# A change to a kernel

A Trainium2 kernel in raw Bass. Each change is traced through the code before it is run; then its result is given, and at the end why.

## The inputs

From the reference program:

~~~python
D_MODEL = 1024
BATCH = 1
SEQ = 256
DEPTH = 2
N_META = 16
EPS = 1e-6
GATE_CLAMP = 1.0 - 1e-6
CONV_DIM = D_MODEL // 2
CONV_K = 31
MLA_HEADS = D_MODEL // 128
Q_RANK = D_MODEL // 4
KV_RANK = D_MODEL // 8
NOPE_DIM = 64
ROPE_DIM = 32
V_DIM = 64
QK_DIM = NOPE_DIM + ROPE_DIM
ROPE_BASE = 10000.0
Q_BLOCK = 128
HGRN_HEADS = D_MODEL // 256
HGRN_DK = 128
HGRN_DV = (D_MODEL // 2) // HGRN_HEADS
HGRN_CHUNK = 64
D_FF = 4 * D_MODEL
N_BRANCH = 3
SPLIT_SIZES = (
    2 * CONV_DIM,
    Q_RANK,
    KV_RANK,
    ROPE_DIM,
    HGRN_HEADS * HGRN_DK,
    HGRN_HEADS * HGRN_DK,
    HGRN_HEADS * HGRN_DV,
    HGRN_HEADS * HGRN_DV,
    N_BRANCH * D_MODEL,
)
SPLIT_POINTS = tuple(int(s) for s in np.cumsum(SPLIT_SIZES)[:-1])
N_IN = int(sum(SPLIT_SIZES))
DEEPNORM_ALPHA = (2.0 * DEPTH) ** 0.25
DEEPNORM_BETA = (8.0 * DEPTH) ** -0.25
LN_EPS = 1e-5
N_ATTN_HEADS = 8
REL_BUCKETS = 32
REL_MAX_DIST = 2048
A_HEADS = 8
A_HEAD_DIM = D_MODEL // 16
A_BLOCK = 128
def setup_inputs(seed=0):
    out = dict(first_inputs(seed))
    for name, value in second_inputs(seed + 1).items():
        if name != "x":
            out[name + "_2"] = value
    return out
def setup_inputs(seed=0):
    import zlib
    import numpy as np
    out = dict(_drawn_inputs(seed))
    spreads = {}
    factors = {'conv_ln_b': 4.386,
     'q_a_norm_g': 3.512,
     'q_norm_g': 3.492,
     'k_norm_g': 3.84,
     'rel_bias_2': 4.632,
     'ab_conv_2': 2.825,
     'ab_head_norm_2': 34.105,
     'c_gate_b_2': 8.0,
     'c_cmp_pos_2': 4.663,
     'moe_br_g_2': 7.07,
     'moe_br_e_2': 26.068}
    for name, (base, spread) in spreads.items():
        noise = np.random.default_rng([zlib.crc32(name.encode()), seed]).standard_normal(out[name].shape)
        drawn = base * np.exp(spread * noise) if base else spread * noise
        out[name] = jnp.asarray(drawn.astype(out[name].dtype))
    for name, factor in factors.items():
        out[name] = (out[name] * factor).astype(out[name].dtype)
    return out
~~~

## The kernel

This version passes the check below. Parts that the changes do not touch are left out, as marked.

~~~python
from contextlib import ExitStack
import numpy as np
import concourse.bass as bass
from concourse import mybir
F32 = mybir.dt.float32
F32R = mybir.dt.float32r
I32 = mybir.dt.int32
ALU = mybir.AluOpType
ACT = mybir.ActivationFunctionType
AX = mybir.AxisListType
D = 1024
KT = D // 128
# ... lines 13 to 15 left out
T = SEQ + N_META
TOK1 = [(0, 128), (128, 128), (256, T - 256)]
TP = 288
# ... lines 19 to 21 left out
HEADS = 8
NOPE, ROPE, QK, VD = 64, 32, 96, 64
H4 = 4
SB = 32
# ... lines 26 to 58 left out
def weight_stream(i):
    out = []
    for l in range(DEPTH):
        w = i["w_in"][l]
        at = np.cumsum([0, 1024, 256, 128, 32, 512, 512, 512, 512, 3072])
# ... lines 64 to 69 left out
        r[:, NOPE:QK] = rope
# ... lines 71 to 73 left out
        uq = i["w_uq"][l].reshape(2, 128, HEADS, QK).transpose(2, 1, 0, 3)
        out += [padded(uq.reshape(2, 4, 128, 2 * QK).transpose(0, 2, 1, 3).reshape(2, 128, 8 * QK))]
# ... lines 76 to 97 left out
    return np.concatenate(out, axis=0)
# ... lines 99 to 102 left out
    return np.concatenate(out, axis=0)
def layout(widths):
    at, out = 0, {}
# ... lines 106 to 109 left out
PARAMS, NPAR = layout(
    [(f"{n}{l}", c) for l in range(DEPTH) for n, c in (
        ("norm1", 8), ("convw", 4 * CONV_K), ("convb", 4), ("clng", 4), ("clnb", 4), ("qa", 2), ("kva", 1),
        ("qn", 1), ("kn", 1), ("lb", 4), ("hn", 4), ("norm2", 8),
        ("lng0_", 8), ("lnb0_", 8), ("lng1_", 8), ("lnb1_", 8), ("router", KT * 20), ("rbias", 20))]
    + [("ibias", 1), ("fbias", 1), ("abconv", 8 * 4), ("abhead", 4), ("wif", KT * 8),
# ... lines 116 to 122 stand in the diff
    def put(name, a):
        at, n = PARAMS[name]
        a = np.asarray(a, np.float32)
        a = a.reshape(a.shape[0], -1)
        out[: a.shape[0], at : at + n] = a
    col = lambda v: np.asarray(v).reshape(-1, 128).T
    turns = [None, None]
    for l in range(DEPTH):
        put(f"norm1{l}", col(i["norm1_g"][l]))
        put(f"convw{l}", i["conv_w"][l].reshape(CONV_K, 4, 128).transpose(2, 1, 0))
        put(f"convb{l}", col(i["conv_b"][l]))
        put(f"clng{l}", col(i["conv_ln_g"][l]))
        put(f"clnb{l}", col(i["conv_ln_b"][l]))
        put(f"qa{l}", col(i["q_a_norm_g"][l]))
        put(f"kva{l}", col(i["kv_a_norm_g"][l]))
        for c, name in enumerate(("q", "k")):
            g = np.asarray(i[f"{name}_norm_g"][l], np.float32)
            put(f"{name}n{l}", np.concatenate([g[:NOPE], np.ones(ROPE)])[:, None])
            turns[c] = g[NOPE:], np.roll(g[NOPE:], ROPE // 2)
        put(f"lb{l}", col(i["hgrn_lb_logits"][l]))
        put(f"hn{l}", col(i["hgrn_norm_g"][l]))
        put(f"norm2{l}", col(i["norm2_g"][l]))
        for j in range(2):
            put(f"lng{j}_{l}", col(i["ln_g_2"][l, j]))
            put(f"lnb{j}_{l}", col(i["ln_b_2"][l, j]))
        r = np.concatenate([i["moe_wr_g_2"][l], i["moe_wr_e_2"][l].transpose(1, 0, 2).reshape(D, 16)], axis=1)
        put(f"router{l}", r.reshape(KT, 128, 20).transpose(1, 0, 2))
        put(f"rbias{l}", np.concatenate([i["moe_br_g_2"][l], i["moe_br_e_2"][l].reshape(-1)])[None])
        at = PARAMS[f"rbias{l}"][0]
        out[NOPE:QK, at : at + 4] = np.stack([turns[0][0], turns[0][1], turns[1][0], turns[1][1]], axis=1)
    put("ibias", i["ab_gate_b_2"][0, :4][:, None])
    put("fbias", i["ab_gate_b_2"][0, 4:][:, None])
    put("abconv", i["ab_conv_2"][0].reshape(4, 8, 128).transpose(2, 1, 0))
    put("abhead", col(i["ab_head_norm_2"][0]))
    put("wif", i["ab_w_in_2"][0][:, 3584:3592].reshape(KT, 128, 8).transpose(1, 0, 2))
    put("pos", i["c_cmp_pos_2"][0].transpose(2, 0, 1))
    put("wcg", i["c_w_in_2"][0][:, 2560:2584].reshape(KT, 128, 24).transpose(1, 0, 2))
    put("cgbias", i["c_gate_b_2"][0][None])
    put("rel", i["rel_bias_2"])
    return out
def constants():
    out = np.zeros((128, NCONST), np.float32)
    def put(name, a, row=0):
        at, n = CONSTS[name]
        out[row : row + a.shape[0], at : at + n] = a.reshape(a.shape[0], -1)
    p = np.arange(128)
    put("ident", np.eye(128))
    put("flip", np.eye(128)[::-1])
    put("ones", np.ones((128, 128)))
    put("causal", np.where(np.arange(528)[None] - 256 <= p[:, None], 0.0, NEG))
    d = p[:, None] + 128 - np.arange(256)[None]
    n = ((d <= 128).astype(int) + (d % 4 == 0) + (d % 16 == 0)) * (d >= 0)
    put("logcount", np.where(n > 0, np.log(np.maximum(n, 1)), NEG))
    s, t = (p % SB)[:, None], np.arange(SB)[None]
    inside = [(s // 8 == t // 8) & (s <= t)] + [(s // (2 * n) == t // (2 * n)) & (s // n < t // n) for n in (8, 16)]
    put("blocks", np.concatenate(inside, axis=1).astype(float))
# ... lines 179 to 181 left out
    put("cos", np.concatenate([np.cos(ang)] * 2), NOPE)
    put("sin", np.concatenate([-np.sin(ang), np.sin(ang)]), NOPE)
    n = np.maximum(255 - np.arange(384), 0)
# ... lines 185 to 191 stand in the diff
class Lane:
    def __init__(self, eng, step):
        self.eng, self.step, self.count = eng, step, {}
    def __call__(self, ins, sem=None):
        sem = sem or self.step
# ... lines 197 to 199 left out
class Splits:
    def __init__(self):
        self.chunks, self.marks, self.known = [], {}, ()
        self.first, self.routed = {}, {}
        self.slot, self.turn, self.before, self.last = [], [], [], {}
        self.by_pool = []
    def place(self, routed):
# ... lines 207 to 212 left out
        before = self.last.get(slot)
        self.slot.append(slot)
        self.before.append(before)
        self.turn.append(1 if before is None else self.turn[before] + 1)
# ... lines 217 to 223 left out
class Follower:
# ... lines 225 to 227 left out
    def __call__(self, mark):
        while not self.paused and self.next < min(self.splits.limit(mark), self.ceilings[0]):
            self.one()
    def one(self):
        self.split(self.next, self.splits.chunks[self.next])
        self.next += 1
    def to(self, n):
        while self.next < n:
            self.one()
class Banks:
    def __init__(self, psum, full, free):
        self.psum, self.full, self.free = psum, full, free
        self.next, self.uses, self.of, self.held = 0, [0] * 8, {}, set()
    def hold(self, key, bank):
        self.of[key] = (bank, self.uses[bank])
        self.uses[bank] += 1
        self.held.add(bank)
    def take(self, pe, key, bank=None):
        while bank is None and self.next in self.held:
# ... lines 247 to 251 left out
        assert key not in self.of, key
        self.of[key] = (bank, n)
# ... lines 254 to 256 left out
    def tile(self, key):
        return self.psum[:, self.of[key][0], :]
# ... lines 259 to 269 left out
def build_program(nc, stream, params, consts, x_in, out, scratch):
    n_chunks = stream.shape[0] // 128
    with ExitStack() as ctx:
# ... lines 273 to 275 left out
        def sem(name):
            if name not in sems:
                sems[name] = ctx.enter_context(nc.semaphore(name))
            return sems[name]
# ... lines 280 to 286 left out
        RS = sb("RS", TP)
        MU = sb("MU", TP)
        psum = ctx.enter_context(nc.psum_tensor("psum", [128, 8, 512], F32))
# ... lines 290 to 302 left out
        with ExitStack() as parts:
# ... lines 304 to 308 left out
            for l in range(DEPTH):
                width = T - first_column(l)
                row = -(-width // 64) * 64
                with ExitStack() as phase:
                    for tile, name, n in ((F1_HI, "F1_HI", FH), (F1_LO, "F1_LO", FH), (FN_HI, "FN_HI", KT), (FN_LO, "FN_LO", KT)):
                        tile.append(sb(f"{name}{l}", n, row, dtype=F32R, stack=phase)[:, :, :width])
                    F1.append(sb(f"F1{l}", 4, width, stack=phase))
                    assert 2 * (KT + FH) * row + 4 * width <= size
# ... lines 317 to 336 left out
        def at_region(*shape):
            n = int(np.prod(shape))
            v = region[:, used[0] : used[0] + n]
            used[0] += n
            assert used[0] <= region.shape[1], (used[0], region.shape)
            if len(shape) == 2:
                return v.rearrange("p (a b) -> p a b", a=shape[0])
            if len(shape) == 3:
                return v.rearrange("p (a b c) -> p a b c", a=shape[0], b=shape[1])
            return v
        HC = at_region(4, T + CONV_K - 1)
        CO = at_region(4, T)
        HB = at_region(4, TP)
        HK = at_region(4, TP)
# ... lines 351 to 357 stand in the diff
        KR = at_region(T)
        work = used[0]
        LV = [at_region(4, TP) for _ in range(5)]
        LV += [SQ[:, 4 * TP * j : 4 * TP * j + 4 * TP].rearrange("p (h t) -> p h t", h=4) for j in range(2)]
        HAT = at_region(3, 4, TP)
        NEAR = at_region(3, 4, SB)
# ... lines 364 to 379 left out
            return v[:, :, :, :n], v[:, :, :, n:]
        used[0] = work
        QH = at_region(HEADS, T)
        KH = at_region(HEADS, T)
# ... lines 384 to 389 stand in the diff
        AQ = at_region(KT, 256)
        AK = at_region(KT, 256)
        AV = at_region(2, 512)
        BV = at_region(2, 512)
        BIN = at_region(8, 259)
        BC = at_region(8, 256)
        SBO = at_region(4, 256)
        YAB = at_region(KT, 256)
        ROWS = SQ[:, :2048].rearrange("p (r t) -> p r t", r=8)
        COLS = at_region(16)
        P = [GATES[1][:, :, :].rearrange("p k t -> p (k t)")[:, 512 * j : 512 * j + 512].rearrange("p (i t) -> p i t", i=2) for j in range(4)]
        P += [MIX[:, :, :].rearrange("p k t -> p (k t)")[:, 512 * j : 512 * j + 512].rearrange("p (i t) -> p i t", i=2) for j in range(2)]
        PT = [at_region(384) for _ in range(4)]
# ... lines 403 to 408 left out
        KC = at_region(30)
        VC = at_region(2, 128)
        CG = at_region(2, 24)
        BLK = [b.rearrange("p (i n) -> p i n", i=32) for b in (at_region(960), MIX[:, :, :].rearrange("p k t -> p (k t)")[:, 1024:1984])]
        CHID = BC
        def par(name, rows=128):
            at, n = PARAMS[name]
            return PAR[:rows, at : at + n]
        def cst(name, lo=0, n=None, rows=128):
            at, w = CONSTS[name]
            return CST[:rows, at + lo : at + lo + (w if n is None else n)]
# ... lines 420 to 425 stand in the diff
        arrived = [sem(f"weights_arrived{s}") for s in range(ROUTED_RING)]
        w_used, split_hi, split_lo, split_pool, split_used = (sem(n) for n in ("weights_used", "split_hi", "split_lo", "split_pool", "split_used"))
        splits = Splits()
# ... lines 429 to 434 left out
        def _(pe):
# ... lines 436 to 439 left out
            def mm(dst, w, x, start=True, stop=True, done=None):
                if isinstance(w, tuple):
                    mm(dst, w[0], x[0], start, False)
                    mm(dst, w[0], x[1], False, False)
                    mm(dst, w[1], x[0], False, stop, done)
                    return
                ins = nc.tensor.matmul(dst, w, x, start=start, stop=stop, skip_group_check=True)
                if done is not None:
                    ins.then_inc(done, 1)
                    filled(done)
                elif state["release"]:
                    ins.then_inc(state["release"].pop(0), 1)
            def turn(dst, src, k, done=None):
                ins = nc.tensor.transpose(dst, src, ident(k))
                if done is not None:
                    ins.then_inc(done, 1)
                    filled(done)
            def columns(w, lo, n):
                return tuple(p[:, lo : lo + n] for p in w) if isinstance(w, tuple) else w[:, lo : lo + n]
            def chunk(split=False, routed=None, by_pool=False):
# ... lines 460 to 470 left out
                pe.wait_ge(arrived[splits.slot[n]], 16 * splits.turn[n])
# ... lines 472 to 485 left out
            def tokens(key, x, tiles):
                dsts = [take(*key, i) for i in range(len(tiles))]
                for c in range(4):
                    w = chunk(isinstance(x(0, 0, 128), tuple))
                    splits.marks[(*key, "chunks")] = (len(splits.chunks), state["n"])
                    for i, (lo, n) in enumerate(tiles):
# ... lines 492 to 513 left out
            def start():
                dst, done = take("bucket_bias")
                mm(dst[:HEADS, :384], PAR[:BUCKETS, PARAMS["rel"][0] : PARAMS["rel"][0] + HEADS], BUCKET[:BUCKETS, :], done=done)
                for l in range(DEPTH):
                    dst, done = take("router_offset", l)
                    mm(dst[:, :20], ones(1, 128), par(f"rbias{l}", 1), True, False)
                    for k in range(KT):
                        shift = par(f"lnb0_{l}")[:, k : k + 1].to_broadcast([128, 128])
# ... lines 522 to 524 left out
            def bias():
                pe.wait_ge(sem("hankel"), 16)
                for g in range(4):
                    dst, done = take("bias", g)
                    mm(dst[:, :], cst("flip"), SQ[:, 512 * g : 512 * g + 512], done=done)
# ... lines 530 to 544 left out
            def hgrn_rows(l):
                for j in range(4):
                    banks.await_read(pe, ("hi", l, j))
                for i, (lo, n) in enumerate(TOK1):
                    dst, done = take("hi_rows", l, i)
                    for j in range(4):
                        turn(dst[:n, 128 * j : 128 * j + 128], HB[:, j, lo : lo + n], 128, done if j == 3 else None)
# ... lines 552 to 570 left out
            def hgrn_far(l):
                ready = lambda j: pe.wait_ge(sem("level_ready"), NS * l + j + 1)
                both, both_done = take("far", l, 2)
                ready(0)
                for a in range(2):
                    for h in range(4):
                        at = 256 + 128 * a + SB * h
                        mm(both[:, at : at + SB], LV[0][:, h, 128 * a : 128 * a + 128], LV[0][:, h, 256:TP])
                dst, done = take("far", l, 0)
                ready(1)
                for h in range(4):
                    mm(dst[:, 128 * h : 128 * h + 128], LV[1][:, h, 0:128], LV[1][:, h, 128:256], done=done if h == 3 else None)
                dst, done = take("far", l, 1)
                ready(2)
                for a in range(2):
                    for h in range(4):
                        lo, at = 128 * a, 256 * a + 64 * h
# ... lines 588 to 607 stand in the diff
                for i in range(3):
                    banks.await_read(pe, ("far", l, i))
                pe.wait_ge(sem("near_placed"), 3 * l + 3)
                banks.await_read(pe, ("hi_rows", l, 2))
                for h in range(4):
                    dst, done = take("ho", l, h)
                    for s, (lo, k) in enumerate(TOK1):
                        mm(dst[:, lo:TP], HV[:k, s, 128 * h : 128 * h + 128], HAT[:k, s, h, lo:TP], s == 0, s == 2, done if s == 2 else None)
            def row_sums(key, x, rows, heads, lo=0, hi=None):
                if lo == 0:
# ... lines 618 to 627 stand in the diff
            def hgrn_spread(l):
                pe.wait_ge(sem("row_roots"), 3 * l + 1)
                for h in range(4):
                    spread(("hgrn_root", l, h), h, 128, 4, HR)
# ... lines 632 to 636 left out
            def mla_q(l):
                pe.wait_ge(sem("latents"), 2 * l + 1)
                for g in range(2):
                    w = chunk()
                    for h in range(4):
                        dst, done = take("q", l, 4 * g + h)
                        for k in range(2):
                            mm(dst[:QK, :T], w[:, 192 * h + 96 * k : 192 * h + 96 * k + 96], CQ[:, k, :], k == 0, k == 1, done if k else None)
                state["release"] += [state["held"]]
                state["held"] = None
            def mla_kv(l):
# ... lines 648 to 652 left out
                for i, (lo, n) in enumerate(TOK1):
                    dst, done = take("v", l, i)
                    mm(dst[:n, :], CKV[:, lo : lo + n], w[:, 512:1024], done=done)
            def head_sums(l, which, lo):
                if lo == 0:
                    pe.wait_ge(sem("head_squares"), 2 * l + which + 1)
                row_sums(("head_var", l, which), lambda h: SQ[:QK, T * h : T * h + T], QK, HEADS, lo, lo + 4)
            def key_spread(l, lo):
                if lo == 0:
                    pe.wait_ge(sem("row_roots"), 3 * l + 2)
                for h in range(lo, lo + 4):
                    spread(("head_root", l, h), h, QK, HEADS, MU)
            def query_roots(l):
# ... lines 666 to 672 stand in the diff
                    dst, done = take("att", l, h, i)
                    mm(dst[:n, : lo + n], QH[:QK, h, lo : lo + n], KH[:QK, h, : lo + n], done=done)
            def att_turn(l, h):
                pe.wait_ge(sem("att_probs"), HEADS * l + h + 1)
                dst, done = take("att_turned", l, h)
                base = (0, T, T + T - 128)
                for i, (lo, n) in enumerate(TOK1):
                    for s in range(i + 1):
                        k = TOK1[s][1]
                        turn(dst[:k, base[s] + lo - 128 * s : base[s] + lo - 128 * s + n], P2[h % 3][:n, i, 128 * s : 128 * s + k], n,
                             done if (i, s) == (2, 2) else None)
            def att_values(l, p):
# ... lines 685 to 693 stand in the diff
                at = first_column(l)
                parts = lambda k: (FN_HI[l][:, k, :], FN_LO[l][:, k, :])
                tiles = [(take("mix_out", l, m), x, till(name, KT * l)) for m, x, name in ((0, lambda k: MIX[:, k, at:], "mixed"), (1, parts, "mix_split"))]
                w, kept = [], None
                for lo, hi in ((0, KT - 2), (KT - 2, KT)):
                    for m, ((dst, done), x, ready) in enumerate(tiles):
# ... lines 700 to 724 left out
            def ab_in():
                for i, name in enumerate(("aq", "ak")):
# ... lines 727 to 742 left out
            def gate_rows():
                pe.wait_ge(sem("gate_rows"), 1)
                dst, done = take("gate_cols")
                for i in range(2):
                    for a in range(2):
                        turn(dst[:, 8 * i + 4 * a : 8 * i + 4 * a + 4], ROWS[:4, 1 + a, 128 * i : 128 * i + 128], 4,
                             done if (i, a) == (1, 1) else None)
            def a_scores(h):
# ... lines 751 to 753 left out
                rows = slice(64 * (h % 2), 64 * (h % 2) + 64)
                for i in range(2):
                    dst, done = take("a", h, i)
                    mm(dst[:, : 128 * i + 128], AQ[rows, h // 2, 128 * i : 128 * i + 128], AK[rows, h // 2, : 128 * i + 128], done=done)
            def turn_probs(key, ready, count, p):
                pe.wait_ge(sem(ready), count)
                dst, done = take(*key)
                for i, s, b in ((0, 0, 0), (1, 0, 128), (1, 1, 256)):
                    turn(dst[:, b : b + 128], p[:, i, 128 * s : 128 * s + 128], 128, done if s else None)
            def a_turn(h):
                turn_probs(("a_turned", h), "a_probs", h + 1, P[h % 2])
            def a_values(p):
                dst, done = take("a_pv", p)
                for h in (2 * p, 2 * p + 1):
                    banks.await_read(pe, ("a_turned", h))
                    row = dst[64 * (h % 2) : 64 * (h % 2) + 64, :]
                    mm(row[:, 0:256], AV[:, 0, 64 * h : 64 * h + 64], PT[h % 2][:, 0:256], True, False)
                    mm(row[:, 128:256], AV[:, 1, 64 * h : 64 * h + 64], PT[h % 2][:, 256:384], False, True, done if h % 2 else None)
            def b_scores(h):
                if h == 0:
                    pe.wait_ge(sem("bqk_ready"), 1)
                for i in range(2):
                    dst, done = take("b_row", h, i)
                    mm(dst[:, :256], ident(4)[:, h : h + 1].to_broadcast([4, 128]), ROWS[:4, 0, :], done=done)
# ... lines 778 to 830 left out
                pe.wait_ge(sem("before"), l + 1)
                dst, done = take("iota", l, bank=3)
                mm(dst[:, :128], ones(128, 128), BEF[:, :], done=done)
            def router(l):
                pe.wait_ge(sem("logits"), l + 1)
                for i in range(2):
                    dst, done = take("router", l, i, bank=i)
                    turn(dst[:, :20], LOGITS[:, 128 * i : 128 * i + 128], 20, done)
# ... lines 839 to 913 left out
            def rows(l, part, e, c):
# ... lines 915 to 936 left out
            def scatter(l, s):
                for m in range(KT):
                    if m % 4 == 0:
                        banks.await_read(pe, ("moe", l, "rows", s, m // 4))
# ... lines 941 to 1049 left out
        SCALE_MLA = QK ** -0.5
# ... lines 1051 to 1054 left out
        def _(act):
            lane = Lane(act, sem("scalar_step"))
            def split(s, n):
                act.wait_ge(arrived[splits.slot[n]], 16 * splits.turn[n])
# ... lines 1059 to 1070 left out
            def evacuate(key, dst, n=T, f=ACT.Copy, rows=128, **kw):
                fn_free(dst, wait_bank(*key)[:rows, :n], f, key, **kw)
            def root(key, dst, n, count, rows=128, eps=0):
                evacuate(key, dst, n, ACT.Sqrt, rows, scale=1.0 / count, bias=cst("eps", eps, 1, rows))
            def ready_root():
                fn(RS[:1, T : T + 1], cst("eps", 0, 1, 1), ACT.Sqrt)
# ... lines 1077 to 1087 left out
            def norm(r):
# ... lines 1089 to 1099 left out
                root(("norm", r), RS[:, :T], T, D)
# ... lines 1101 to 1112 left out
            def hgrn_in(l):
# ... lines 1114 to 1119 left out
                for j in range(4):
                    evacuate(("hi", l, j), HB[:, j, :T], f=ACT.Silu)
            def hgrn_rows(l):
                for i, (_, n) in enumerate(TOK1):
                    evacuate(("hi_rows", l, i), HV[:n, i, :], 512, rows=n)
            def mla_in(l):
# ... lines 1126 to 1132 left out
                fn_free(KR[NOPE:QK, :], wait_bank("rope", l)[NOPE:QK, :T], ACT.Copy, ("rope", l))
# ... lines 1134 to 1152 left out
            def conv_var(l):
                root(("conv_var", l), CONV_ROOT, T, 512)
# ... lines 1155 to 1159 left out
            def hgrn_log(l):
                act.wait_ge(sem("clamped"), l + 1)
                fn(HB[:, :, :T], HB[:, :, :T], ACT.Ln, sem("logs"), scale=-1.0, bias=1.0)
            def hgrn_exps(l, j):
                act.wait_ge(sem("level_args"), NS * l + j + 1)
                x = LV[j][:, :, : (TP if j in (0, 4, 5, 6) else 256)]
                if j == NS - 1:
                    fn(HB[:, :, :], x, ACT.Exp, scale=-1.0)
                fn(x, x, ACT.Exp, sem("level_exps"))
            def hgrn_far(l):
                rows = lambda src, n: src.rearrange("p (h t) -> p h t", h=4)
                fn_free(HAT[:, 0, :, 128:256], rows(wait_bank("far", l, 0)[:, :], 128), ACT.Copy, ("far", l, 0))
                src = wait_bank("far", l, 1)
                for a in range(2):
                    dst, part = HAT[:64, a, :, 128 * a + 64 : 128 * a + 128], rows(src[:64, 256 * a : 256 * a + 256], 64)
# ... lines 1175 to 1179 left out
                for a in range(2):
                    fn(HAT[:, a, :, 256:TP], rows(src[:, 256 + 128 * a : 384 + 128 * a], SB), ACT.Copy)
                for a in range(2):
                    for r in (0, 64):
                        lo = 128 * a + r + SB
                        dst, part = HAT[r : r + SB, a, :, lo : lo + SB], rows(src[r : r + SB, 128 * a : 128 * a + 128], SB)
# ... lines 1186 to 1189 left out
            def hgrn_place(l, a):
                banks.await_read(act, ("near", l, a))
                n = 4 if a < 2 else 1
                for r in range(n):
                    lo, at = 128 * a + SB * r, slice(SB * r, SB * r + SB)
                    fn(HAT[at, a, :, lo : lo + SB], NEAR[at, a, :, :], ACT.Copy, sem("near_placed") if r == n - 1 else None)
            def hgrn_values(l):
                for h in range(4):
                    evacuate(("ho", l, h), HO[:, h, :T])
# ... lines 1199 to 1205 stand in the diff
            def mla_q(l):
                for h in range(HEADS):
                    evacuate(("q", l, h), QH[:QK, h, :], rows=QK)
            def mla_kv(l):
                for h in range(HEADS):
                    evacuate(("k", l, h), KH[:NOPE, h, :], rows=NOPE)
                for i, (_, n) in enumerate(TOK1):
                    evacuate(("v", l, i), MV[:n, i, :], 512, rows=n)
            def head_squares(l, which):
                src = (QH, KH)[which][:QK, :, :].rearrange("p h t -> p (h t)")
                if which:
                    wait_bank("head_var", l, 0)
                fn(SQ[:QK, : HEADS * T], src, ACT.Square, sem("head_squares"))
            def key_rows(l):
                fn(KH[NOPE:QK, :, :], bc(KR[NOPE:QK, None, :], [ROPE, HEADS, T]), ACT.Copy)
            def turned_key_rows(l):
                act.wait_ge(sem("key_turned"), l + 1)
                fn(KH[NOPE:QK, :, :], bc(MU[NOPE:QK, None, :T], [ROPE, HEADS, T]), ACT.Copy, sem("keys_turned"))
# ... lines 1224 to 1231 stand in the diff
                for i, (lo, n) in enumerate(TOK1):
                    p = P2[h % 3][:n, i, : lo + n]
                    fn(p, p, ACT.Exp, sem("att_exps"), scale=QUERY_SCALE[:n, i, h : h + 1], bias=SM[:n, s + 4 + i : s + 5 + i], accum_out=SM[:n, s + 8 + i : s + 9 + i])
# ... lines 1235 to 1315 left out
            def b_root(g):
                root(("b_var", g), AQ[:, 2 * g : 2 * g + 2, :].rearrange("p h t -> p (h t)"), 512, 128, eps=1)
            def layer_norm(r):
# ... lines 1319 to 1322 left out
                root(("ln_var", r), RS[:, :256], 256, D, eps=1)
# ... lines 1324 to 1340 left out
            def moe_lead(l):
# ... lines 1342 to 1357 left out
                for k in range(KT):
# ... lines 1359 to 1365 left out
                    if k == 1:
                        evacuate(("gates_turned", l), GATT[:4, :], 256, rows=4)
# ... lines 1368 to 1379 left out
            def rows(l, part, e, c):
# ... lines 1381 to 1386 left out
            def rows_down(l, e, c):
                if (e % GROUP, c) == (GROUP - 1, 3):
                    abreast(l, "rows_down", e, c)
                    s = e // GROUP - 1
                    for h in range(2):
                        src = wait_bank("moe", l, "rows", s, h)[:, :].rearrange("p (c n) -> p c n", c=4)
# ... lines 1393 to 1456 left out
        def _(dve):
# ... lines 1458 to 1503 left out
            def bounds():
                dve.wait_ge(sem("lower_bound_exps"), 1)
                tt(ST[:, 16:20], ST[:, 8:12], ST[:, 12:16], ALU.add)
                lane(nc.vector.reciprocal(ST[:, 16:20], ST[:, 16:20]))
# ... lines 1508 to 1519 left out
            def bias():
                for g in range(4):
                    src = wait_bank("bias", g)[:, :].rearrange("p (h c) -> p h c", h=2)
                    mask = bc(cst("causal", 128, 256)[:, None, :], [128, 2, 256])
                    count = bc(cst("logcount")[:, None, :], [128, 2, 256])
                    tt(BIAS_C[:, 2 * g : 2 * g + 2, :], src, mask, ALU.add)
                    free(nc.vector.tensor_tensor(BIAS_A[:, 2 * g : 2 * g + 2, :], src, count, ALU.add), "bias", g)
            def weighted(r, k):
                at = first_column(r // 2) if r % 2 else 0
                g = par(f"norm{1 + r % 2}{r // 2}")[:, k : k + 1]
                stt(WEIGHTED[:, k, at:], XT[:, k, at:], g, bc(cst("ones", 0, 1), [128, T - at]), ALU.mult, ALU.mult, sem("weighted"))
            def norm(r):
# ... lines 1532 to 1536 left out
                reciprocal_root(("norm", r), RS[:, :T])
                g = par(f"norm{1 + r % 2}{r // 2}")
                for k in range(KT):
                    stt(HN[:, k, :], XT[:, k, :], g[:, k : k + 1], RS[:, :T], ALU.mult, ALU.mult, sem("normed"))
# ... lines 1541 to 1551 left out
            def conv_taps(l):
# ... lines 1553 to 1557 left out
                def glu(j):
                    src = wait_bank("conv_a", l, j)
                    banks.await_read(dve, ("conv_g", l, j))
                    if j == 0:
                        tt(MIX[:, 0, :], MIX[:, 0, :], RS[:, :T], ALU.mult)
# ... lines 1563 to 1585 left out
            def conv_norm(l):
                mean(("conv_mean", l), MU[:, :T], T, 512)
                tt(CO[:, :, :], CO[:, :, :], bc(MU[:, None, :T], [128, 4, T]), ALU.subtract, sem("conv_centered"))
# ... lines 1589 to 1605 left out
            def hgrn_scaled(l):
# ... lines 1607 to 1610 left out
                if l:
                    lane(nc.vector.memset(HB[:, :, T:TP], 0.0))
            def hgrn_log(l):
                wait_bank("hi_rows", l, 2)
                ts(HB[:, :, :T], HK[:, :, :T], CLAMP, None, ALU.min, done=sem("clamped"))
            def hgrn_sum(l):
                dve.wait_ge(sem("logs"), l + 1)
                one = bc(cst("ones", 0, 1), [128, TP])
                for j in range(4):
                    lane(nc.vector.tensor_tensor_scan(HB[:, j, :], one, HB[:, j, :], 0.0, ALU.mult, ALU.add))
            def hgrn_spans(l):
                for a in range(2):
                    lane(nc.vector.memset(HAT[:, a, :, 128 * a : 128 * a + 128], 0.0))
                for j, n in enumerate(SPANS):
                    (early, late), (to_early, to_late) = halves(HB, n), halves(LV[j], n)
# ... lines 1626 to 1628 left out
                b, x = (v[:, :, :].rearrange("p h (g x) -> p (h g) x", x=8) for v in (HB, LV[NS - 1]))
                tt(x, b, bc(b[:, :, 4:5], list(b.shape)), ALU.subtract, sem("level_args"))
            def hgrn_scale(l, j):
# ... lines 1632 to 1634 left out
                if j == NS - 1:
                    tt(HB[:, :, :], HB[:, :, :], HK[:, :, :], ALU.mult)
                    tt(LV[j][:, :, :], LV[j][:, :, :], HQ[:, :, :], ALU.mult, sem("level_ready"))
                    return
                (early, late), (k, _), (_, q) = (halves(v, SPANS[j]) for v in (LV[j], HK, HQ))
                tt(late, late, q, ALU.mult)
                tt(early, early, k, ALU.mult, sem("level_ready"))
            def hgrn_near(l, a):
                src = wait_bank("near", l, a)
                n = 128 if a < 2 else SB
                for v in range(3):
                    mask = bc(cst("blocks", SB * v, SB, n).bitcast(I32)[:, None, :], [n, 4, SB])
                    part = src[:n, 128 * v : 128 * v + 128].rearrange("p (h t) -> p h t", h=4)
                    ins = nc.vector.copy_predicated(NEAR[:n, a, :, :], mask, part)
                    if v == 2:
                        free(ins, "near", l, a)
                    else:
# ... lines 1652 to 1658 stand in the diff
                    free(nc.vector.tensor_tensor(HO[:, h, :T], src[:, :T], HO[:, h, :T], ALU.mult), "hgrn_root", l, h)
                    stt(HO[:, h, :T], HO[:, h, :T], par(f"hn{l}")[:, h : h + 1], HG[:, h, :], ALU.mult, ALU.mult, sem("hgrn_done"))
            def mla_norm(l):
                reciprocal_root(("cq_var", l), RS[:, :T])
                for k in range(2):
                    stt(CQ[:, k, :], CQ[:, k, :], par(f"qa{l}")[:, k : k + 1], RS[:, :T], ALU.mult, ALU.mult, sem("latents") if k else None)
                reciprocal_root(("ckv_var", l), MU[:, :T])
                stt(CKV[:, :], CKV[:, :], par(f"kva{l}"), MU[:, :T], ALU.mult, ALU.mult, sem("latents"))
            def turn_gain(l, which, shuffled):
                at = PARAMS[f"rbias{l}"][0] + 2 * which + shuffled
                return PAR[NOPE:QK, at : at + 1]
            half_turned = [(i + ROPE // 2) % ROPE for i in range(ROPE)]
            COS, SIN = (CST[NOPE:QK, CONSTS[n][0] : CONSTS[n][0] + T] for n in ("cos", "sin"))
            def hgrn_values(l):
                r = slice(NOPE, QK)
                banks.await_read(dve, ("rope", l))
                lane(nc.vector.stream_shuffle(MU[r, :T], KR[r, :], half_turned))
                stt(MU[r, :T], MU[r, :T], turn_gain(l, 1, 1), SIN, ALU.mult, ALU.mult)
                stt(RS[r, :T], KR[r, :], turn_gain(l, 1, 0), COS, ALU.mult, ALU.mult)
                tt(MU[r, :T], MU[r, :T], RS[r, :T], ALU.add, sem("key_turned"))
            def turn_queries(l):
                r = slice(NOPE, QK)
# ... lines 1681 to 1683 left out
            def turned_queries(l):
                r = slice(NOPE, QK)
                dve.wait_ge(sem("head_squares"), 2 * l + 1)
                stt(QH[r, :, :], QH[r, :, :], turn_gain(l, 0, 0), bc(COS[:, None, :], [ROPE, HEADS, T]), ALU.mult, ALU.mult)
# ... lines 1688 to 1695 stand in the diff
                for h in range(lo, lo + 4):
                    src = wait_bank("head_root", l, h)
                    ins = nc.vector.scalar_tensor_tensor(KH[:QK, h, :], KH[:QK, h, :], par(f"kn{l}", QK), src[:QK, :T], ALU.mult, ALU.mult)
                    free(ins, "head_root", l, h)
            def query_roots(l):
                src = wait_bank("query_roots", l)
                for i, (_, n) in enumerate(TOK1):
                    at = slice(HEADS * i, HEADS * i + HEADS)
# ... lines 1704 to 1709 left out
            def att_scores(l, h):
                s = 16 * (h % 3)
                for i, (lo, n) in enumerate(TOK1):
# ... lines 1713 to 1715 left out
                    ins = nc.vector.tensor_tensor_reduce(P2[h % 3][:n, i, : lo + n], src[:n, : lo + n], cst("causal", 256 - lo, lo + n)[:n, :],
# ... lines 1717 to 1719 left out
            def att_norm(l, h):
                s = 16 * (h % 3)
                dve.wait_ge(sem("att_exps"), 3 * (HEADS * l + h + 1))
                lane(nc.vector.reciprocal(SM[:128, s + 12 : s + 14], SM[:, s + 8 : s + 10]))
                lane(nc.vector.reciprocal(SM[:16, s + 14 : s + 15], SM[:16, s + 10 : s + 11]))
                for i, (lo, n) in enumerate(TOK1):
# ... lines 1726 to 1746 left out
            def b_gates():
                for row, g, name in ((4, 0, "ibias"), (3, 1, "fbias")):
                    src = wait_bank("if", g)
                    free(nc.vector.tensor_scalar(ROWS[:4, row, :], src[:4, :256], par(name, 4), None, ALU.add), "if", g)
# ... lines 1751 to 1753 left out
                lane(nc.vector.tensor_tensor_scan(ROWS[:4, 7, :], bc(cst("ones", 0, 1, 4), [4, 256]), ROWS[:4, 6, :], 0.0, ALU.mult, ALU.add))
# ... lines 1755 to 1789 left out
            def a_norm(h):
                s = 32 + 16 * (h % 2)
                dve.wait_ge(sem("a_exps"), 2 * (h + 1))
                lane(nc.vector.reciprocal(SM[:, s + 12 : s + 14], SM[:, s + 8 : s + 10]))
# ... lines 1794 to 1796 left out
            def b_scores(h):
                if h == 0:
                    follow.paused = True
                for i in range(2):
# ... lines 1801 to 1804 left out
                    tt(P[2 + h % 2][:, i, :n], src[:, :n], cst("causal", 256 - 128 * i, n), ALU.add, sem("b_masked"))
                    free(nc.vector.memset(SM[:, 31:32], 0.0), "b_row", h, i)
            def b_norm_weights(h):
# ... lines 1808 to 1816 left out
                lane(nc.vector.reciprocal(SM[:, s : s + 2], SM[:, s : s + 2]))
# ... lines 1818 to 1823 left out
            def b_mean(g):
                pair = slice(2 * g, 2 * g + 2)
# ... lines 1826 to 1852 left out
            def layer_norm(r):
                mean(("ln_mean", r), MU[:, :256], 256, D)
                for k in range(KT):
                    tt(HT[:, k, :], HT[:, k, :], MU[:, :256], ALU.subtract, sem("ln_centered"))
# ... lines 1857 to 1861 left out
                ts(BEF[:, :], cst("causal", 256, 128), 0.0, None, ALU.is_lt, done=sem("before"))
# ... lines 1863 to 1870 left out
            def ln_scale(r, tiles):
                for k in tiles:
                    if r % 2 == 0 and k < KT - 1:
                        dve.wait_ge(sem("router_read"), (KT - 1) * (r // 2) + k + 1)
                    tt(HT[:, k, :], HT[:, k, :], RS[:, :256], ALU.mult, sem("ln_scaled"))
# ... lines 1876 to 1932 left out
            def expert_weights(l):
# ... lines 1934 to 1940 left out
                one, two = pair(104), pair(112)
# ... lines 1942 to 1965 left out
            def rows(l, part, e, c):
# ... lines 1967 to 1977 left out
            def rows_down(l, e, c):
                if (e % GROUP, c) == (GROUP - 1, 3):
                    abreast(l, "rows_down", e, c)
                    s = e // GROUP - 1
                    for h in range(2):
                        dve.wait_ge(sem("rows_out_hi"), 6 * l + 2 * s + h + 1)
                        src = wait_bank("moe", l, "rows", s, h)[:, :].rearrange("p (c n) -> p c n", c=4)
# ... lines 1985 to 2144 left out
        def _(sp):
# ... lines 2146 to 2149 left out
            def load(n, row):
                sp.dma_start(ring_slot(n), stream[bass.ds(row, 128), :]).then_inc(arrived[splits.slot[n]], 16)
            maker = {n: split_pool if by_pool else split_lo for n, by_pool in zip(splits.chunks, splits.by_pool)}
            rank, counts = [], {}
# ... lines 2154 to 2158 left out
            for n in range(n_chunks):
                if splits.before[n] is not None:
                    sp.wait_ge(*rank[splits.before[n]])
# ... lines 2162 to 2175 left out
def experts_order(l):
    row = lambda part, e: [("rows_down" if part == "down" else "rows", l, *(() if part == "down" else (part,)), e, c) for c in range(4)]
# ... lines 2178 to 2279 left out
~~~

## The check

Each version is built for the chip and then run in the instruction-level simulator with its race detector on. The run must end, and the outputs must be finite and agree with the reference within bounds. A version can fail by a data race, a semaphore race, a deadlock, NaN or inf, wrong values, a read of memory that it has not written, or a refusal by the build. The simulator fills memory that was never written with NaN and refuses most reads of bytes that still belong to an earlier tile.

## Change 1, to the kernel above

~~~diff
--- before.py
+++ after.py
@@ -116,7 +116,7 @@
        ("pos", 64), ("wcg", KT * 24), ("cgbias", 24), ("rel", HEADS)])
 CONSTS, NCONST = layout([
     ("ident", 128), ("flip", 128), ("ones", 128), ("causal", 528), ("logcount", 256), ("blocks", 3 * SB),
-    ("cos", T), ("sin", T), ("rank", 4), ("pick", 31), ("eps", 2), ("bucket", 384)])
+    ("cos", T), ("sin", T), ("rank", 4), ("pick", 33), ("eps", 2), ("bucket", 384)])
 KEPT = NCONST - 384
 def parameters(i):
     out = np.zeros((128, NPAR), np.float32)
@@ -185,7 +185,7 @@
     exact = BUCKETS // 2
     large = exact + (np.log(np.maximum(n, 1) / exact) / np.log(MAX_DIST / exact) * (BUCKETS - exact)).astype(int)
     put("bucket", (np.where(n < exact, n, np.minimum(large, BUCKETS - 1))[None] == np.arange(BUCKETS)[:, None]).astype(float))
-    put("pick", np.tile(np.eye(31)[15], (128, 1)))
+    put("pick", np.tile(np.eye(33)[1], (128, 1)))
     put("eps", np.tile([EPS, LN_EPS], (128, 1)))
     put("rank", np.tile([4.0, 3.0, 2.0, 1.0], (128, 1)))
     return out
@@ -351,7 +351,6 @@
         HQ = at_region(4, TP)
         HG = at_region(4, T)
         HV = at_region(3, 512)
-        HR = RS[:, :T]
         CQ = at_region(2, T)
         CKV = at_region(T)
         MV = HV
@@ -384,6 +383,7 @@
         RSQ = at_region(HEADS, T)
         P2 = [at_region(3, T) for _ in range(2)] + [SQ[:, : 3 * T].rearrange("p (i t) -> p i t", i=3)]
         PT2 = [at_region(432) for _ in range(2)]
+        HR = at_region(T)
         OT = CO
         HO = HB
         used[0] = 0
@@ -420,6 +420,7 @@
         def ones(k, m):
             return cst("ones", 0, m, k)
         ident = lambda k: cst("ident", 0, k, k)
+        IDENT = cst("ident")
         HT = XT[:, :, N_META:T]
         LOGITS = SQ[:20, 2048:2304]
         banks = Banks(psum, [sem(f"bank_full{b}") for b in range(8)], [sem(f"bank_free{b}") for b in range(8)])
@@ -588,20 +589,20 @@
                         mm(dst[:64, at : at + 64], LV[2][:, h, lo : lo + 64], LV[2][:, h, lo + 64 : lo + 128], done=done if (a, h) == (1, 3) else None)
                 ready(3)
                 for a in range(2):
-                    for r in (0, 64):
-                        for h in range(4):
+                    for h in range(4):
+                        for r in (0, 64):
                             lo, at = 128 * a + r, 128 * a + SB * h
                             mm(both[r : r + SB, at : at + SB], LV[3][:, h, lo : lo + SB], LV[3][:, h, lo + SB : lo + 2 * SB],
-                               done=both_done if (a, r, h) == (1, 64, 3) else None)
+                               done=both_done if (a, h, r) == (1, 3, 64) else None)
             def hgrn_near(l, a):
                 pe.wait_ge(sem("level_ready"), NS * l + NS)
                 dst, done = take("near", l, a)
                 n = 4 if a < 2 else 1
-                for r in range(n):
-                    lo = 128 * a + SB * r
-                    for v, (k, q) in enumerate(((HB, LV[6]), (LV[5], LV[5]), (LV[4], LV[4]))):
-                        for h in range(4):
-                            at = 128 * v + SB * h
+                for v, (k, q) in enumerate(((HB, LV[6]), (LV[5], LV[5]), (LV[4], LV[4]))):
+                    for h in range(4):
+                        at = 128 * v + SB * h
+                        for r in range(n):
+                            lo = 128 * a + SB * r
                             mm(dst[SB * r : SB * r + SB, at : at + SB], k[:, h, lo : lo + SB], q[:, h, lo : lo + SB],
                                done=done if (r, v, h) == (n - 1, 2, 3) else None)
             def hgrn_values(l):
@@ -618,10 +619,13 @@
                     take(*key)
                 dst, done = banks.tile(key), banks.filled(key)
                 for h in range(lo, heads if hi is None else hi):
-                    mm(dst[:heads, :T], cst("pick", 15 - h, heads, rows), x(h), h == 0, h == heads - 1, done if h == heads - 1 else None)
-            def spread(key, row, rows, heads, roots):
+                    at = 32 * (h % 4)
+                    mm(dst[at : at + 32, :T], cst("pick", 1 - h // 4, 32, rows), x(h), h < 4, h >= heads - 4, done if h == heads - 1 else None)
+            def spread(key, head, rows, heads, roots):
                 dst, done = take(*key)
-                mm(dst[:rows, :T], ident(heads)[:, row : row + 1].to_broadcast([heads, rows]), roots[:heads, :T], done=done)
+                row = slice(32 * (head % 4), 32 * (head % 4) + heads // 4)
+                one = IDENT[row, row.start + head // 4 : row.start + head // 4 + 1]
+                mm(dst[:rows, :T], one.to_broadcast([heads // 4, rows]), roots[row, :T], done=done)
             def hgrn_norm(l):
                 pe.wait_ge(sem("hgrn_squares"), l + 1)
                 row_sums(("hgrn_var", l), sq, 128, 4)
@@ -666,7 +670,9 @@
                 pe.wait_ge(sem("row_roots"), 3 * l + 3)
                 dst, done = take("query_roots", l)
                 for i, (lo, n) in enumerate(TOK1):
-                    turn(dst[:n, HEADS * i : HEADS * i + HEADS], HR[:HEADS, lo : lo + n], HEADS, done if i == 2 else None)
+                    for j in range(4):
+                        row = slice(32 * j, 32 * j + 2)
+                        mm(dst[:n, HEADS * i + j : HEADS * i + HEADS : 4], HR[row, lo : lo + n], IDENT[row, 32 * j : 32 * j + 2], done=done if (i, j) == (2, 3) else None)
             def att_scores(l, h):
                 banks.await_read(pe, ("head_root", l, h))
                 for i, (lo, n) in enumerate(TOK1):
@@ -685,9 +691,10 @@
                 dst, done = take("pv", l, p)
                 for h in (2 * p, 2 * p + 1):
                     banks.await_read(pe, ("att_turned", l, h))
-                    row = dst[64 * (h % 2) : 64 * (h % 2) + 64, :]
-                    for s, (lo, k) in enumerate(TOK1):
-                        b = (0, T, T + T - 128)[s]
+                for s, (lo, k) in enumerate(TOK1):
+                    b = (0, T, T + T - 128)[s]
+                    for h in (2 * p, 2 * p + 1):
+                        row = dst[64 * (h % 2) : 64 * (h % 2) + 64, :]
                         mm(row[:, lo:T], MV[:k, s, 64 * h : 64 * h + 64], PT2[h % 2][:k, b : b + T - lo], s == 0, s == 2,
                            done if (h % 2, s) == (1, 2) else None)
             def mix_out(l):
@@ -1199,7 +1206,7 @@
                 fn(SQ[:, : 4 * T].rearrange("p (h t) -> p h t", h=4), HO[:, :, :T], ACT.Square, sem("hgrn_squares"))
                 ready_root()
             def hgrn_norm(l):
-                root(("hgrn_var", l), HR[:4, :], T, 128, 4)
+                root(("hgrn_var", l), HR[:, :], T, 128)
             def mla_norm(l):
                 root(("cq_var", l), RS[:, :T], T, 256)
                 root(("ckv_var", l), MU[:, :T], T, 128)
@@ -1224,8 +1231,8 @@
             def head_roots(l):
                 ready_root()
                 wait_bank("hgrn_root", l, 3)
-                root(("head_var", l, 0), HR[:HEADS, :], T, QK, HEADS)
-                root(("head_var", l, 1), MU[:HEADS, :T], T, QK, HEADS)
+                root(("head_var", l, 0), HR[:, :], T, QK)
+                root(("head_var", l, 1), MU[:, :T], T, QK)
             def att_scores(l, h):
                 act.wait_ge(sem("att_max"), HEADS * l + h + 1)
                 s = 16 * (h % 3)
@@ -1652,7 +1659,7 @@
                         lane(ins)
             def hgrn_norm(l):
                 banks.await_read(dve, ("hgrn_var", l))
-                lane(nc.vector.reciprocal(HR[:4, :], HR[:4, :]), sem("row_roots"))
+                lane(nc.vector.reciprocal(HR[:, :], HR[:, :]), sem("row_roots"))
             def hgrn_spread(l):
                 for h in range(4):
                     src = wait_bank("hgrn_root", l, h)
@@ -1688,8 +1695,8 @@
                 tt(QH[r, :, :], QH[r, :, :], RSQ[r, :, :], ALU.add)
             def head_recips(l):
                 banks.await_read(dve, ("head_var", l, 1))
-                lane(nc.vector.reciprocal(MU[:HEADS, :T], MU[:HEADS, :T]), sem("row_roots"))
-                lane(nc.vector.reciprocal(HR[:HEADS, :], HR[:HEADS, :]), sem("row_roots"))
+                lane(nc.vector.reciprocal(MU[:, :T], MU[:, :T]), sem("row_roots"))
+                lane(nc.vector.reciprocal(HR[:, :], HR[:, :]), sem("row_roots"))
             def key_spread(l, lo):
                 if lo == 0:
                     dve.wait_ge(sem("keys_turned"), l + 1)
~~~

### Trace

1. The hunks in order.
   - `CONSTS`, `constants`: `pick` goes from 31 to 33 columns, its 1 from column 15 to column 1.
   - Region: `HR` stops being `RS[:, :T]` and becomes `at_region(T)` after `PT2`.
   - `IDENT` names the whole identity.
   - `hgrn_far`, `hgrn_near`: loop order.
   - `row_sums`, `spread`: head h moves from row h to row 32*(h%4)+h//4.
   - `query_roots`: three transposes become twelve matmuls in one bank.
   - `att_values`: the two heads of a pair are interleaved.
   - ACT and DVE: roots and reciprocals of `HR` and `MU` cover 128 partitions.

2. `pick`. For h<4, `cst("pick", 1, 32)` takes columns 1..32 and the 1 is first, so the sum lands in row at+0. For h=4..7 it takes columns 0..31 and lands in at+1. 1+32=33 stays inside. The 1056-byte-or-less growth of constants is 8 bytes per partition. Closed by the new width.

3. `row_sums`. Heads 0..3 go to rows 0, 32, 64, 96 with start (`h < 4`); heads 4..7 accumulate in the same quadrants with stop. Does one head's start clear another's bits? The Trainium skill's PSUM page says that the clear covers the bank times the quadrants written, and each head has its own quadrant. With heads=4, start and stop fall on the same matmul. With 8, the calls `lo=0` and `lo=4` add to the right quadrants. Each matmul writes 32 rows, so all 128 rows are defined, and idle rows hold 0.

4. Roots. Idle rows become sqrt(0+1e-6)=0.001, then 1000 after the reciprocal: finite. Live rows hold the same statistics as before. No division by zero.

5. `spread`. For h=5 with 8 heads: rows 32..33, column 32+1 of `IDENT`, which selects row 33, where head 5 lies. For h=3 with 4 heads: row 96, column 96, K=1. Both operands start at the same 32-multiple. Each call takes its own bank. Correct.

6. `query_roots`. For i=0, j=1: weights `HR[32:34, 0:128]`, moving 2x2 identity, output columns 1 and 5, which are heads 1 and 5. For i=2, j=3: n=16, columns 19 and 23. Every one of the 24 columns is written once, and the last matmul signals `done`. Start clearing bits does no harm, because nothing accumulates. One suspicion remains: j=0..3 use different row tiles and write one bank and the same quadrants. The skill's PSUM page says that different row tiles may not access one bank at the same time, and no wait stands between these matmuls. This is a real hazard on silicon; whether the check's simulator reports it is not settled by the printed code.

7. `hgrn_far`, `hgrn_near`. The order of independent matmuls changes. The last is now (a,h,r)=(1,3,64), and for near (v,h,r)=(2,3,n-1); each is the one that carries `done`. Each output piece is written once with full K. Closed by the unchanged set of outputs.

8. `att_values`. Both `await_read` calls now precede the matmuls. The turned banks for 2p and 2p+1 were needed before the pair could finish already, and no matmul here feeds the second turn. Even and odd heads write partitions 0..63 and 64..127, so starts at s=0 touch separate quadrants. The final matmul is s=2 with the odd head, which is the `done` condition. No fault.

9. `MU` over 128 rows. DVE leaves the turned key in `MU[64:96]`; ACT's `turned_key_rows` copies it to `KH`. The second `root` in `head_roots` now overwrites those rows. If ACT runs `turned_key_rows` first, the value has been consumed; if later, the keys are wrong. The calling order is left out, so no finding rests on this. DVE's reciprocal waits for the bank read by that root.

10. `HR` position. From `work`: QH 2176, KH 2176, RSQ 2176, P2 1632, PT2 864, total 9024 elements. HR is therefore [9024, 9296). The hgrn scratch from the same `work`: LV 5*1152=5760, HAT 3456 to 9216, NEAR 384 to 9600. So the region had already reached 9600 and there is no space failure.

11. Overlap. HR covers HAT[2], head 3, from column 96 on, and 80 elements of NEAR: `NEAR[:,0,0,:]`, `NEAR[:,0,1,:]` and half of `NEAR[:,0,2,:]`. Before the change the attention buffers ended at 9024, so nothing in that list touched NEAR at 9216.

12. Is the overlap a race within a layer? The hgrn sums come from squares of `HO`, after all `ho` evacuations, hence after PE read HAT and ACT copied NEAR. HAT[2] is then refilled for columns 256:288 by `hgrn_place` in the next layer, the only columns that PE reads there. That part closes.

13. NEAR in layer 1. `hgrn_near` writes with `copy_predicated(NEAR[:n, a, :, :], mask, part)`. The masks together cover only s <= t inside each 32 block, so entries with s > t keep what was there. `hgrn_place` copies the whole 32x32 block into HAT, and `hgrn_values` multiplies all of it. Those entries must be zero. Who zeroes them per layer? `hgrn_spans` clears only HAT for a=0,1; `if l:` in `hgrn_scaled` clears only `HB[:, :, T:TP]`; `hgrn_near` has no memset. The zeroing of NEAR is in left-out lines. Since `if l:` restores just HB, a single clear at the start is the reading that fits: masked positions are the same each layer and nothing used to spoil the others.

14. Consequence on that reading. After layer 0, HR holds head reciprocals: about 1000 in every row outside 32j and 32j+1. In layer 1 the s > t entries for heads 0 and 1 and part of 2, token tile 0, carry these values into HAT. Future tokens enter with weight near 1000, and the normalised hgrn output for those heads is wrong, yet finite. The memory has been written, so no uninitialised read is reported. Order is also kept through PE and the bank waits, so no race is needed.

15. Weighing. The arithmetic of picks, spreads and starts holds. Three points depend on unseen matter: the row-tile sharing in step 6, the ACT order in step 9, and the place where NEAR is cleared in step 13. The last has the strongest printed support and would fail on every schedule. The forecast is wrong values from layer 1, with a pass possible if NEAR is cleared in each layer.

Verdict before the run: it gives wrong values (chance of passing: 38 in 100).

### Result

The version failed with a data race.

~~~text
PsumBankConflict: PSUM bank conflict (core 0): PE WRITE(psum) and the earlier PE WRITE(psum) both use PSUM bank 0, partitions 0-31, and nothing orders them: the earlier instruction is PE instruction #1438 and engine PE is only synchronized with PE instructions through #1409. PSUM collision: two Tensor Engine matmuls from different row tiles (stationary operands at SBUF partitions 0 and 32, tiling mode 32x128) write the same PSUM bank quadrant (partitions 0-127 and 0-127) without ordering. The PE array runs different row tiles of one tiling mode concurrently; on trn2 this is NRT error 1004 (PSUM_COLLISION) at 4 or more fp32 columns per matmul and silently wrong sums at 1-2 columns.
Prior Instruction I-1715 :  PE Matmult wait:S[bank_free0]>=14 out=[dt.float32@psum_set:[[4096, 128], [4, 2]]] in=[dt.float32@CST_set:[[1847, 2], [1, 2]], dt.float32@region_set+18488:[[19417, 2], [1, 128]]] start_tensor_calc=True stop_tensor_calc=True tile_size=(32, 128) tile_position=(0, 0) 
Current Instruction I-1716 :  PE Matmult out=[dt.float32@psum_set+1:[[4096, 128], [4, 2]]] in=[dt.float32@CST_set+59136:[[1847, 2], [1, 2]], dt.float32@region_set+639832:[[19417, 2], [1, 128]]] start_tensor_calc=True stop_tensor_calc=True tile_size=(32, 128) tile_position=(32, 0) 
~~~

## Trying a fix

Step 6: #1438 is `query_roots` at j=0, and the current write, SBUF partition 32, is j=1, both in bank 0. One 128-row tile must read `HR`. Step 13's overlap is mended too: column 18488 puts `HR` over `NEAR` from 18680; `PT2[0]` is clear of it.

~~~diff
--- before.py
+++ after.py
@@ -384,5 +384,5 @@
         P2 = [at_region(3, T) for _ in range(2)] + [SQ[:, : 3 * T].rearrange("p (i t) -> p i t", i=3)]
         PT2 = [at_region(432) for _ in range(2)]
-        HR = at_region(T)
+        HR = PT2[0][:, :T]
         OT = CO
         HO = HB
@@ -671,7 +671,7 @@
                 dst, done = take("query_roots", l)
                 for i, (lo, n) in enumerate(TOK1):
-                    for j in range(4):
-                        row = slice(32 * j, 32 * j + 2)
-                        mm(dst[:n, HEADS * i + j : HEADS * i + HEADS : 4], HR[row, lo : lo + n], IDENT[row, 32 * j : 32 * j + 2], done=done if (i, j) == (2, 3) else None)
+                    for j in range(2):
+                        at = HEADS * i + 4 * j
+                        mm(dst[:n, at : at + 4], HR[:, lo : lo + n], IDENT[:, j:128:32], done=done if (i, j) == (2, 1) else None)
             def att_scores(l, h):
                 banks.await_read(pe, ("head_root", l, h))
~~~

All six matmuls now use the full row tile; columns j, 32+j, 64+j, 96+j select heads 4j to 4j+3, and idle rows, finite, meet zeros. `PT2[0]` is first filled after `att_probs`, which likely needs the query roots, so `HR` is dead by then. No region space is added. The order of the `MU` root and `turned_key_rows`, step 9, stays unseen and is the main remaining risk. Chance of passing: 77 in 100.

The patched version passed the check.

The pass confirms that the six `query_roots` matmuls, all on one row tile, cure the collision without added waits; a chip was not tried. "One 128-row tile must read `HR`" is too strong: separate banks or waits would also serve. The four-tile split of these reads is given up. The `HR` move was not tested alone, and its need rests on a guess at left-out lines, the clearing of `NEAR`.

## Why change 1 failed

The Trainium skill's PSUM page decides the case: different row tiles may not write one bank and quadrant at once, and software has to order them; disjoint columns do not help. Before the change, the three transposes read `HR[:HEADS, ...]` from partition 0, so one row tile did all the writes. A chip would be harmed: with two columns per matmul, the sums are silently wrong.

The trace in hindsight. Step 6 found the pair and the rule, then left the result open: "whether the check's simulator reports it is not settled by the printed code". The check lists a data race among its failures, so this unordered pair, read from printed lines, belonged first in step 15, and the verdict of wrong values named the wrong failure.

Steps 13 and 14 instead assumed, from lines not printed, that `NEAR` is cleared only once, so step 15 was wrong to give that point "the strongest printed support" and to count the row-tile sharing among the points that depend on unseen matter. The overlap itself is right, but no run shown here tests whether it spoils a value: the first stopped at the collision, and the patched version had moved `HR`. Step 9's worry about `MU` did not come true, since the patched version keeps those rows and passes.

To carry over. When small-K matmuls are spread over operands starting at partitions 0, 32, 64 and 96, check that no two from different row tiles of one tiling mode write one PSUM bank and quadrant without a wait or an explicit drain; disjoint columns and PE issue order do not protect them. A hazard proved from printed lines ranks above one that rests on an unseen initialisation.
